# A change to a kernel

A Trainium2 kernel in raw Bass. Each change is traced through the code before it is run; then its result is given, and at the end why.

## The inputs

From the reference program:

~~~python
D_MODEL = 1024
BATCH = 1
SEQ = 512
DEPTH = 1
RET_HEADS = 4
RET_DK = 256
RET_DV = 512
RET_QK = RET_HEADS * RET_DK
RET_V = RET_HEADS * RET_DV
RET_CHUNK = 128
ROPE_BASE = 10000.0
LRU_WIDTH = 1536
LRU_BLOCKS = 8
LRU_BLOCK = LRU_WIDTH // LRU_BLOCKS
CONV_WIDTH = 4
LRU_C = 8.0
N_GROUPS = 4
EXPERTS_PER_GROUP = 8
N_EXPERTS = N_GROUPS * EXPERTS_PER_GROUP
TOP_K = 2
D_EXPERT = 512
MOE_ROWS = 128
IN_WIDTHS = (RET_QK, RET_QK, RET_V, RET_V, LRU_WIDTH, LRU_WIDTH, 2 * D_MODEL)
LN_EPS = 1e-5
DEEPNORM_ALPHA = (2.0 * DEPTH) ** 0.25
DEEPNORM_BETA = (8.0 * DEPTH) ** -0.25
kernel_name = 'hybrid_retention_rglru_hmoe_deepnorm'
~~~

The reference program's inputs, by name, type and shape:

~~~text
x: float32 [1, 512, 1024]
w_in: float32 [1, 1024, 11264]
b_merge: float32 [1, 2048]
conv_w: float32 [1, 4, 1536]
conv_b: float32 [1, 1536]
w_rg_r: float32 [1, 8, 192, 192]
b_rg_r: float32 [1, 1536]
w_rg_i: float32 [1, 8, 192, 192]
b_rg_i: float32 [1, 1536]
lru_lambda: float32 [1, 1536]
w_ret_o: float32 [1, 2048, 1024]
w_lru_o: float32 [1, 1536, 1024]
w_out: float32 [1, 1024, 1024]
ln1_g: float32 [1, 1024]
ln1_b: float32 [1, 1024]
w_group: float32 [1, 1024, 4]
b_group: float32 [1, 4]
w_exp_router: float32 [1, 1024, 32]
b_exp_router: float32 [1, 32]
w_e_gate: float32 [1, 32, 1024, 512]
w_e_up: float32 [1, 32, 1024, 512]
w_e_down: float32 [1, 32, 512, 1024]
ln2_g: float32 [1, 1024]
ln2_b: float32 [1, 1024]
~~~

## The kernel

This version passes the check below. Parts that the changes do not touch are left out, as marked.

~~~python
from contextlib import ExitStack
import numpy as np
import concourse.bass as bass
from concourse import mybir
F32 = mybir.dt.float32
F32R = mybir.dt.float32r
BF16 = mybir.dt.bfloat16
I32 = mybir.dt.int32
ALU = mybir.AluOpType
ACT = mybir.ActivationFunctionType
AX = mybir.AxisListType.X
ds = bass.ds
P = 128
TOKENS, D = 512, 1024
TT = TOKENS // P
KD = D // P
# ... lines 17 to 19 left out
GROUPS, PER_GROUP, EXPERTS, FE = 4, 8, 32, 512
OFF_Q, OFF_K, OFF_V = 0, HEADS * DK, 2 * HEADS * DK
OFF_G = OFF_V + HEADS * DV
OFF_U = OFF_G + HEADS * DV
OFF_GATE = OFF_U + WIDTH
OFF_MERGE = OFF_GATE + WIDTH
EPS = 1e-5
ALPHA = 2.0 ** 0.25
ROWS = 64
BLOCKS = TOKENS // ROWS
MAX_OVERFLOW = (2 * TOKENS) // ROWS - 1
# ... lines 31 to 36 stand in the diff
U_GREC = U_LRU + 24
U_LO = U_GREC + 8
U_QK0 = U_LO + 16
U_HEAD = U_QK0 + 4
U_LAST = U_HEAD + 48
U_GRET = U_LAST + 8
U_RET3 = U_GRET + 8
U_OUT = U_RET3 + 4
U_END = U_OUT + 8
MRING = 21
M_END = 6 * EXPERTS
LAST = EXPERTS - 1
def gu_unit(e):
    return 6 * e - 2 if e else 0
# ... lines 51 to 63 left out
class Steps:
    def __init__(self, eng, sem):
        self.eng, self.sem, self.done, self.more = eng, sem, 0, 0
    def __call__(self, ins):
        ins.then_inc(self.sem, 1)
        self.done += 1
    def wait(self):
        self.eng.wait_ge(self.sem, self.done + self.more)
    def enter(self, i, per):
        self.more, self.start, self.per = i * per, self.done, per
    def leave(self, times):
        assert self.done - self.start == self.per, (self.done - self.start, self.per)
        self.more, self.done = 0, self.start + self.per * times
def layer(nc, io, out):
    ctx = ExitStack()
    with ctx:
# ... lines 80 to 83 left out
        def sem(name):
            return ctx.enter_context(nc.semaphore(name))
        bank = ctx.enter_context(nc.psum_tensor("bank", [P, 8, 512], F32))
# ... lines 87 to 90 left out
        x_rows = at("x_rows", 144, [P, TT, D])
# ... lines 92 to 114 left out
        wo_hi = at("wo_hi", 0, [P, 2, KD, D // 2], F32R)
        wo_lo = [at("wo_lo0", 144, [P, KD, D // 2], F32R), at("wo_lo1", 128, [P, KD, D // 2], F32R)]
        ln1 = at("ln1", 32, [P, 2, D])
        x2 = at("x2", 64, [P, TT, D])
        x2_t = at("x2_t", 192, [P, 2, D])
        m_raw = [at(f"m_raw{n}", kb, [P, 2048]) for n, kb in enumerate((80, 88, 96, 104, 112, 120, 40, 48, 56, 0, 8, 144, 152, 160, 168, 176, 184, 16, 24, 32, 192))]
        xe = at("xe", 128, [P, KD, ROWS])
        gu_sb = at("gu_sb", 130, [P, FE])
        pick = at("pick", 132, [P, TOKENS], F32R)
        y_hi, y_lo = at("y_hi", 134, [P, D // 2], F32R), at("y_lo", 140, [P, D // 2], F32R)
        xg = at("xg", 136, [P, D])
        silu = at("silu", 200, [P, FE // P, ROWS])
        ht, ht_last = at("ht", 201, [P, FE // P, ROWS]), at("ht_last", 202, [P, FE // P, ROWS])
        iota_t = at("iota_t", 142, [P, TOKENS])
        pick_last = at("pick_last", 130, [P, TOKENS], F32R)
        y_hi_last, y_lo_last = at("y_hi_last", 136, [P, D // 2], F32R), at("y_lo_last", 138, [P, D // 2], F32R)
        lists_w = at("lists_w", 203, [P, LIST_COLS], I32)
        bank_x = bank[:, 4, :].rearrange("p (k n) -> p k n", n=ROWS)
        bank_t = bank[:, 5, :].rearrange("p (k n) -> p k n", n=P)
        ln2 = at("ln2", 40, [P, 2, D])
        c = [204.25]
        def small(name, cols, dt=F32, size=4):
            t = at(name, c[0], [P, cols], dt)
            c[0] += (cols * size + 31) // 32 * 32 / 1024
            return t
        ident = small("ident", P)
# ... lines 141 to 146 left out
        stats, mv = small("stats", 12 * TT), small("mv", 2)
        scale_v = small("scale_v", 3)
# ... lines 149 to 165 left out
        slot_i, red, res = rt("slot_i", 32, I32), rt("red", 4), rt("res", 64)
        assert rt_kb[0] <= 204.25
        ids, ids_w = at("ids", 128, [P, 2 * TT, 32]), at("ids_w", 129, [P, 2 * TT, 32])
        hot_r = at("hot_r", 130, [P, 2 * TT, ROWS])
        masked = at("masked", 132, [P, TT * 32])
        prod, mem = at("prod", 132, [P, 2 * TT, 32]), at("mem", 133, [P, 2 * TT, 32])
        over, over_r, over_s = at("over", 134, [P, OVER]), at("over_r", 135, [P, OVER]), at("over_s", 132, [P, OVER])
        mem_bf = at("mem_bf", 135, [P, TT * 32], BF16)
        ones_bf, tri_bf = at("ones_bf", 140, [P, P], BF16), at("tri_bf", 140.25, [P, P], BF16)
        iota_r, over_c = at("iota_r", 140.5, [P, ROWS]), at("over_c", 140.75, [P, OVER])
# ... lines 176 to 181 stand in the diff
        hi_done, split_done, units_done = sem("hi_done"), sem("split_done"), sem("units_done")
        vec_in, x_in, vec_turned, vec_ready = sem("vec_in"), [sem(f"x_in{t}") for t in range(TT)], sem("vec_turned"), sem("vec_ready")
        ident_ok, xt_turned, xt_hi_ok, xt_split = sem("ident_ok"), sem("xt_turned"), sem("xt_hi_ok"), sem("xt_split")
        lam_e, rate_ok, pads_ok = sem("lam_e"), sem("rate_ok"), sem("pads_ok")
        rg_in, rg_hi_ok, rg_split, rg_done = sem("rg_in"), sem("rg_hi_ok"), sem("rg_split"), sem("rg_done")
        cur_ok, u_out, conv_ok, conv_hi_ok, conv_split = sem("cur_ok"), sem("u_out"), sem("conv_ok"), sem("conv_hi_ok"), sem("conv_split")
        gelu_ok, gates_ok, tanh_ok, decay_ok, sqrt_ok, tail_ok, lru_split = sem("gelu_ok"), sem("gates_ok"), sem("tanh_ok"), sem("decay_ok"), sem("sqrt_ok"), sem("tail_ok"), sem("lru_split")
        grec_ok, lo_ok = sem("grec_ok"), sem("lo_ok")
        tables_in = sem("tables_in")
        roped, qk_hi_ok, qk_split = sem("roped"), sem("qk_hi_ok"), sem("qk_split")
        v_hi_ok, v_split = sem("v_hi_ok"), sem("v_split")
        scored, masked_ok, p_hi_ok, p_split, pv_ok = sem("scored"), sem("masked_ok"), sem("p_hi_ok"), sem("p_split"), sem("pv_ok")
# ... lines 194 to 200 stand in the diff
        dve_steps, pool_steps = sem("dve_steps"), sem("pool_steps")
        list_empty, exp_ok, members_ok, ranked, ovf_ok, ovf_turned, addr_ok = (sem(n) for n in ("list_empty", "exp_ok", "members_ok", "ranked", "ovf_ok", "ovf_turned", "addr_ok"))
        list_set, scattered, lists_in, idx_ok, ovf_ready, x2a_ok = (sem(n) for n in ("list_set", "scattered", "lists_in", "idx_ok", "ovf_ready", "x2a_ok"))
        hot_r_ok, ids_ok, ids_w_ok, first_built, weights_built, first_idx = (sem(n) for n in ("hot_r_ok", "ids_ok", "ids_w_ok", "first_built", "weights_built", "first_idx"))
        first_ready = sem("first_ready")
        m_loaded = [sem(f"m_loaded{k}") for k in range(MRING)]
        m_done = sem("m_done")
        xg_in, xe_turned, xe_ok = sem("xg_in"), sem("xe_turned"), sem("xe_ok")
        gu_out, gu_turned, m_silu, ht_ok = sem("gu_out"), sem("gu_turned"), sem("m_silu"), sem("ht_ok")
        pick_ok, yhi_ok, ylo_ok, z_made, z_added = sem("pick_ok"), sem("yhi_ok"), sem("ylo_ok"), sem("z_made"), sem("z_added")
        ovf_in, cur_w_ok, marks = sem("ovf_in"), sem("cur_w_ok"), sem("marks")
        pe_marks, x_idx_set = sem("pe_marks"), sem("x_idx_set")
        ln2_in = sem("ln2_in")
        f_var, f_std, f_ok, stored = (sem(n) for n in ("f_var", "f_std", "f_ok", "stored"))
        w_in = io["w_in"][0].rearrange("(k p) n -> p k n", p=P)
# ... lines 216 to 223 stand in the diff
        def row(v):
            return v.rearrange("a n -> (a n)").partition_broadcast(P)
        block = ctx.enter_context(nc.Block())
        @block.sync
        def _(sp):
            def load(u, dst_cols, src, k):
                sp.wait_ge(split_done, u.n + 1)
                dst = raw[:, u.slot, 0:dst_cols].rearrange("p (k n) -> p k n", k=k)
                sp.dma_start(dst, src).then_inc(loaded[u.slot], 16)
# ... lines 233 to 236 left out
            for name, r, n in vectors:
                src = io[name][0]
                src = src.rearrange("k (t p) -> (k t) p", p=P) if name == "conv_w" else src.rearrange("(t p) -> t p", p=P)
                sp.dma_start(vec_rows[r:r + n, :], src).then_inc(vec_in, 16)
            def load_gates(s):
                sp.wait_ge(rg_split, s + 1)
                for g, w in enumerate((io["w_rg_r"][0], io["w_rg_i"][0])):
# ... lines 244 to 259 left out
            for k in range(KD):
                load_cols(Unit(U_GREC, k), OFF_MERGE + D + P * k)
# ... lines 262 to 271 left out
                         else w_in[:, 2 * j:2 * j + 2, OFF_V + h * DV:OFF_V + h * DV + DV], 2)
                for j in range(4):
                    load_cols(u.ahead(4 + j), h * DV + (OFF_G + P * j))
            def load_ret(h, u):
                for j in range(4):
                    rows = w_ret[:, ds(4 * h, 4), 256 * j:256 * j + 256] if not isinstance(h, int) else w_ret[:, 4 * h:4 * h + 4, 256 * j:256 * j + 256]
                    load(u.ahead(j), 1024, rows, 4)
            sp.wait_ge(lru_split, WT + 3)
            sp.wait_ge(conv_split, WT)
            sp.dma_start(rope[:, :, :], io["rope"].rearrange("a p n -> p a n")).then_inc(tables_in, 16)
# ... lines 282 to 291 stand in the diff
                load_qk(h + 1, Unit(U_HEAD, 8, h, 16))
                load_ret(h, Unit(U_HEAD, 12, h, 16))
            load_vg(HEADS - 1, Unit(U_LAST))
            for k in range(KD):
                load_cols(Unit(U_GRET, k), OFF_MERGE + P * k)
            load_ret(HEADS - 1, Unit(U_RET3))
            for k in range(KD):
                u = Unit(U_OUT, k)
                sp.wait_ge(split_done, u.n + 1)
                sp.dma_start(raw[:, u.slot, :], w_out[k]).then_inc(loaded[u.slot], 16)
# ... lines 302 to 308 stand in the diff
                if n == 9:
                    sp.wait_ge(proj_ok, TT)
                if n == 13:
                    sp.wait_ge(proj_ok, 2 * TT)
                if n == 19:
                    sp.wait_ge(x2_ok, TT)
                if n == 20:
                    sp.wait_ge(routed, TT)
                if n >= MRING:
                    sp.wait_ge(m_done, n + 1 - MRING)
                sp.dma_start(m_raw[n % MRING][:, :].rearrange("p (k n) -> p k n", k=src.shape[1]), src).then_inc(m_loaded[n % MRING], 16)
            def expert(w, e, k0, k1):
# ... lines 321 to 328 stand in the diff
            load_gate_up(0)
            for e in range(LAST):
                load_gate_up(e + 1)
# ... lines 332 to 338 stand in the diff
            with sp.If(n_over > 0):
                sp.wait_ge(scattered, 16 * 16)
                for half in (0, ROWS):
                    sp.dma_start(lists[half:half + ROWS, :], list_dram.rearrange("(p n) a -> p (n a)", p=ROWS)).then_inc(lists_in, 16)
                    sp.dma_start(lists_w[half:half + ROWS, :], list_w_dram.rearrange("(p n) a -> p (n a)", p=ROWS)).then_inc(lists_in, 16)
                with sp.Fori(0, MAX_OVERFLOW) as j:
                    with sp.If(n_over > j):
                        e = sp.value_load(ovf_row[0:1, ds(j + 16, 1)], min_val=0, max_val=EXPERTS - 1)
# ... lines 347 to 354 stand in the diff
            for t in range(TT):
                sp.wait_ge(f_ok, t + 1)
                sp.dma_start(out_view[t], x2[:, t, :]).then_inc(stored, 16)
            sp.wait_ge(stored, 16 * TT)
        @block.gpsimd
        def _(pool):
            steps = Steps(pool, pool_steps)
            pool.memset(ident[:, :], 0.0).then_inc(ident_ok, 1)
            pool.wait_ge(ident_ok, 1)
            pool.affine_select(out=ident[:, :], in_=ident[:, :], compare_op=ALU.not_equal, fill=1.0, base=0,
# ... lines 365 to 368 left out
            pool.dma_start(list_dram.rearrange("(p n) a -> p (n a)", p=P), lists[:, 0:ROWS * LIST_COLS // P]).then_inc(list_empty, 16)
            pool.dma_start(list_w_dram.rearrange("(p n) a -> p (n a)", p=P), lists[:, 0:ROWS * LIST_COLS // P]).then_inc(list_empty, 16)
            pool.wait_ge(ret_out, 8 * HEADS)
            for k in range(KD):
# ... lines 373 to 375 left out
                pool.tensor_tensor(acc[:, k, :], acc[:, k, :], merge[:, k, :], ALU.add).then_inc(acc_ok, 1)
# ... lines 377 to 381 left out
            pool.iota(iota_r[:, :], pattern=[[1, ROWS]], base=0, channel_multiplier=0, allow_small_or_imprecise_dtypes=True)
# ... lines 383 to 385 left out
            pool.memset(xg[:, :], 0.0)
# ... lines 387 to 391 left out
            def gather_rows(idx):
                pool.indirect_dma_start(xg[0:ROWS, :], None, x2_dram, bass.IndirectOffsetOnAxis(ap=idx, axis=0),
# ... lines 394 to 396 left out
            for e in range(EXPERTS):
                if e:
                    pool.wait_ge(xe_turned, e)
                gather_rows(first_x[0:ROWS, e:e + 1])
            pool.wait_ge(ovf_ready, 1)
            n_over = pool.value_load(ovf_row[0:1, 32:33], min_val=0, max_val=MAX_OVERFLOW)
            with pool.If(n_over > 0):
# ... lines 404 to 410 left out
                with pool.Fori(0, MAX_OVERFLOW) as j:
                    with pool.If(n_over > j):
# ... lines 413 to 415 left out
                        pool.tensor_copy(x_idx[0:ROWS, :], lists[0:ROWS, ds(col, 1)]).then_inc(x_idx_set, 1)
                        pool.wait_ge(x_idx_set, j + 1)
                        pool.sem_inc(idx_ok, 1)
                        gather_rows(x_idx[0:ROWS, :])
        @block.scalar
        def _(act):
            def copy(dst, src):
                return act.activation(dst, src, ACT.Copy)
# ... lines 424 to 442 left out
            act.activation(cur[:, 12:24], cur[:, 0:12], ACT.Exp, scale=-1.0).then_inc(lam_e, 1)
# ... lines 444 to 449 left out
            def tail_decay(s, b):
                act.wait_ge(lru_split, 3 * s + 3)
                for j in range(3):
                    act.wait_ge(gates_ok, 6 * s + 2 * j + 1 + 6)
                    act.activation(s_t[:, j, :], r_t[:, j, :], ACT.Tanh, scale=cur_rate[:, 6 * b + j:6 * b + j + 1]).then_inc(tanh_ok, 1)
                for j in range(3):
                    act.wait_ge(tanh_ok, 3 * s + j + 1 + 3)
                    act.activation(r_t[:, j, :], r_t[:, j, :], ACT.Exp, scale=cur_rate[:, 6 * b + 3 + j:6 * b + 4 + j]).then_inc(decay_ok, 1)
                for j in range(3):
                    act.activation(s_t[:, j, :], s_t[:, j, :], ACT.Sqrt).then_inc(sqrt_ok, 1)
            def evict_u(s, b, j, u):
# ... lines 461 to 464 left out
                act.activation(conv[:, j, :], bank[:, j, :], ACT.Identity, bias=cur_v[:, b, 4, j:j + 1],
                               scale=cur_v[:, b, 3, j:j + 1]).then_inc(u_out, 1)
# ... lines 467 to 530 left out
            def act_vg(h, u):
# ... lines 532 to 549 left out
                for t in range(TT):
                    act.wait_ge(var_ok, 4 * h + t + 1)
                    act.activation(scale_v[:, 0:1], mv[:, 1:2], ACT.Sqrt).then_inc(std_ok, 1)
                    act.wait_ge(rstd_ok, 4 * h + t + 1)
                    act.activation(normed[:, t, :], bank[:, t, :], ACT.Identity, bias=scale_v[:, 2:3], scale=scale_v[:, 1:2]).then_inc(normed_ok, 1)
# ... lines 555 to 587 left out
            def x2t_out(t):
                act.wait_ge(x2_ok, t + 1)
                act.dma_start(x2_dram[t * P:(t + 1) * P, :], x2[:, t, :]).then_inc(x2_stored, 16)
# ... lines 591 to 596 left out
            for t in range(TT):
                if t:
                    x2t_out(t - 1)
                act.wait_ge(x2_var, t + 1)
                act.activation(scale_v[:, 0:1], mv[:, 1:2], ACT.Sqrt).then_inc(x2_std, 1)
# ... lines 602 to 605 left out
            for t in range(TT):
                act.activation(x2[:, t, :], x2[:, t, :], ACT.Copy, scale=ALPHA).then_inc(x2a_ok, 1)
            def xe_out(s):
                act.wait_ge(xe_turned, s + 1)
                copy(xe[:, :, :], bank_x[:, :, :]).then_inc(xe_ok, 1)
            def finished(n):
                act.wait_ge(m_done, n + 1)
            def gu_evict(n):
                finished(n + 3)
                copy(gu_sb[:, :].rearrange("q (h b p) -> q h b p", b=2, p=P),
                     bank[:, 0, :].rearrange("q (h p b) -> q h b p", b=2, p=P)).then_inc(gu_out, 1)
            def silu_part(s):
                act.wait_ge(gu_turned, s + 1)
# ... lines 619 to 625 stand in the diff
            act.wait_ge(ovf_ready, 1)
            silu_part(0)
            act.wait_ge(first_ready, 1)
            for e in range(LAST - 1):
                gu_evict(gu_unit(e + 1))
                xe_out(e + 2)
                y_high(down_unit(e), 1, y_hi, first_w[:, e:e + 1])
                silu_part(e + 1)
            gu_evict(gu_unit(LAST))
            silu_part(LAST)
# ... lines 636 to 648 left out
            for t in range(TT):
                act.wait_ge(f_var, t + 1)
                act.activation(scale_v[:, 0:1], mv[:, 1:2], ACT.Sqrt).then_inc(f_std, 1)
        @block.vector
        def _(dve):
            step = Steps(dve, dve_steps)
            def tt(dst, a, b, op):
                return dve.tensor_tensor(dst, a, b, op)
            def sub(dst, a, b_r):
                return dve.tensor_tensor(dst, a, b_r.bitcast(F32), ALU.subtract)
# ... lines 659 to 688 left out
            step(dve.tensor_scalar(q, e, 2.0, None, ALU.add))
# ... lines 690 to 697 left out
            for k in range(8, 0, -1):
                step.wait()
                step(dve.scalar_tensor_tensor(q, q, 1.0 / (2 * k + 1), s2, ALU.add, ALU.mult))
            step.wait()
            step(dve.scalar_tensor_tensor(q, q, 1.0, s, ALU.add, ALU.mult))
            step(dve.tensor_scalar(neg, neg, 0.0, 4.0, ALU.max, ALU.mult))
            step.wait()
            dve.scalar_tensor_tensor(rate[:, :], q, 8.0, neg, ALU.mult, ALU.add).then_inc(rate_ok, 1)
            dve.wait_ge(rate_ok, 1)
            def tail(s, j):
# ... lines 708 to 712 left out
                step(dve.scalar_tensor_tensor(sq, r, 1.0, sq, ALU.add, ALU.mult))
# ... lines 714 to 716 left out
                step(dve.tensor_tensor_scan(sq, r, iv, 0.0, ALU.mult, ALU.add))
# ... lines 718 to 720 left out
            def lru_parts(s):
# ... lines 722 to 724 left out
                for j in range(3):
                    k = 3 * s + j
                    at_k = slice(k, k + 1) if isinstance(k, int) else ds(k, 1)
# ... lines 728 to 731 left out
            def conv_tile(s, b, j):
                dve.wait_ge(u_out, 3 * s + j + 1)
                for tap in (2, 1):
                    step(dve.scalar_tensor_tensor(conv[:, j, :], u_ext[:, j, tap:tap + TOKENS], cur_v[:, b, tap, j:j + 1],
                                                  conv[:, j, :], ALU.mult, ALU.add))
                    step.wait()
                dve.scalar_tensor_tensor(conv[:, j, :], u_ext[:, j, 0:TOKENS], cur_v[:, b, 0, j:j + 1],
                                         conv[:, j, :], ALU.mult, ALU.add).then_inc(conv_ok, 1)
# ... lines 740 to 800 left out
            def rotate(h, a):
                cos, sin = rope[:, 0, :], rope[:, 1, :]
                for x, (f, g, op) in enumerate(((cos, sin, ALU.subtract), (sin, cos, ALU.add))):
# ... lines 804 to 860 left out
            def moments(parts, var, std, rstd, n):
# ... lines 862 to 865 left out
                step(dve.bn_aggr(mv[:, :], stats[:, 0:6 * len(parts)]))
                step.wait()
                dve.tensor_scalar(mv[:, 1:2], mv[:, 1:2], EPS, None, ALU.add).then_inc(var, 1)
                dve.wait_ge(std, n)
                step(dve.reciprocal(scale_v[:, 1:2], scale_v[:, 0:1]))
                step.wait()
                dve.scalar_tensor_tensor(scale_v[:, 2:3], mv[:, 0:1], -1.0, scale_v[:, 1:2], ALU.mult, ALU.mult).then_inc(rstd, 1)
# ... lines 873 to 876 left out
            with dve.Fori(0, HEADS - 1) as h:
# ... lines 878 to 880 left out
                for j in range(4):
# ... lines 882 to 884 left out
                    for k in (2 * j, 2 * j + 1):
                        dve.wait_ge(ret_out, 8 * h + k + 1)
                        tt(acc[:, k, :], acc[:, k, :], bank[:, 4 + k % 4, :], ALU.add).then_inc(ret_out, 1)
# ... lines 888 to 895 left out
            def split_out_lo(n):
# ... lines 897 to 900 left out
                else:
                    for half in range(2):
                        last = sub(wo_lo[half][:, n - U_OUT, :], raw[:, u.slot, 512 * half:512 * half + 512], wo_hi[:, half, n - U_OUT, :])
                    last.then_inc(split_done, 1)
            nxt = U_RET3 + 3
            dve.wait_ge(gret_ok, KD)
            for j in range(4):
# ... lines 908 to 912 left out
                for k in pair:
                    dve.wait_ge(acc_ok, k + 1)
                    tt(g_ret[:, k, :], g_ret[:, k, :], bank[:, 4 + k % 4, :], ALU.mult).then_inc(ret_out, 1)
                for k in pair:
                    dve.wait_ge(ret_out, 8 * HEADS + k + 1)
                    tt(acc[:, k, :], acc[:, k, :], g_ret[:, k, :], ALU.add).then_inc(merged, 1)
                for k in pair:
                    dve.wait_ge(mrg_hi_ok, k + 1)
                    sub(mrg_lo[:, k, :], acc[:, k, :], mrg_hi[:, k, :]).then_inc(mrg_split, 1)
            dve.wait_ge(res_in, 16)
# ... lines 923 to 939 stand in the diff
                    dve.wait_ge(proj_ok, n)
                    z = x2[:, t, 512 * half:512 * half + 512]
                    dve.scalar_tensor_tensor(z, z, ALPHA, bank[:, t, :], ALU.mult, ALU.add).then_inc(z_ok, 1)
# ... lines 943 to 950 stand in the diff
            step(tt(lg, bank[:, 6, 0:TT * 36].rearrange("p (t n) -> p t n", t=TT),
                    b_rt[:, :].unsqueeze(1).to_broadcast([P, TT, 36]), ALU.add))
            step.wait()
            def wide(ap, n):
                return ap.unsqueeze(2).to_broadcast([P, TT, n])
            def first_max(vals, n, iota, best, hot):
                v3 = vals
                h3 = hot.rearrange("p (t n) -> p t n", t=TT)
                step(dve.tensor_reduce(best, v3, AX, ALU.max))
# ... lines 960 to 972 left out
            step(tt(exps.rearrange("p (t n) -> p t n", t=TT), lg[:, :, 0:4], wide(best_g, 4), ALU.subtract))
            m4 = masked[:, :].rearrange("p (t g e) -> p t g e", t=TT, g=GROUPS)
            hg = hot_g[:, :].rearrange("p (t g) -> p t g", t=TT)
            def per_group(ap):
                return ap.unsqueeze(3).to_broadcast([P, TT, GROUPS, PER_GROUP])
            step(tt(m4, lg[:, :, 4:36].rearrange("p t (g e) -> p t g e", g=GROUPS), per_group(hg), ALU.mult))
            step.wait()
            e3 = e8[:, :].rearrange("p (t e) -> p t e", t=TT)
            step(dve.tensor_reduce(e3, m4.rearrange("p t g e -> p t e g"), AX, ALU.add))
            step.wait()
            first_max(e3, PER_GROUP, iota_e, best_1, hot_1[:, :])
            step(dve.scalar_tensor_tensor(e8[:, :], hot_1[:, :], -3.0e38, e8[:, :], ALU.mult, ALU.add))
            step.wait()
            first_max(e3, PER_GROUP, iota_e, best_2, hot_2[:, :])
            tt(diff, best_2, best_1, ALU.subtract).then_inc(exp_ok, 1)
            for k, hot in enumerate((hot_1, hot_2)):
                step(tt(mem[:, TT * k:TT * k + TT, :].rearrange("p t (g e) -> p t g e", g=GROUPS), per_group(hg),
                        hot[:, :].rearrange("p (t e) -> p t e", t=TT).unsqueeze(2).to_broadcast([P, TT, GROUPS, PER_GROUP]), ALU.mult))
            step.wait()
            mem_t = mem_bf[:, :].rearrange("p (t e) -> p t e", t=TT)
            tt(mem_t, mem[:, 0:TT, :], mem[:, TT:2 * TT, :], ALU.add).then_inc(members_ok, 1)
# ... lines 994 to 997 left out
            step(dve.tensor_reduce(red[:, :], exps.rearrange("p (t n) -> p t n", t=TT), AX, ALU.add))
            step.wait()
            step(dve.scalar_tensor_tensor(red[:, :], diff, 1.0, red[:, :], ALU.add, ALU.mult))
# ... lines 1001 to 1011 left out
            step(dve.tensor_reduce(af[:, 0:8], prod[:, :, :], AX, ALU.add))
            step.wait()
            tt(hot_r[:, :, :], iota_r[:, :].unsqueeze(1).to_broadcast([P, 2 * TT, ROWS]), per_pick(af[:, 0:8], ROWS), ALU.is_equal).then_inc(hot_r_ok, 1)
# ... lines 1015 to 1017 left out
            dve.tensor_scalar(first_x[0:ROWS, :], bank[0:ROWS, 3, 0:EXPERTS], float(NO_ROW), None, ALU.add).then_inc(first_idx, 1)
            step(dve.tensor_scalar(first_t[:, :], bank[:, 3, 0:EXPERTS], float(NO_ROW), None, ALU.add))
# ... lines 1020 to 1023 left out
            step(dve.tensor_reduce(af[:, 8:16], prod[:, :, :], AX, ALU.add))
            step.wait()
            rows_log, cols_log, exp_log = (n.bit_length() - 1 for n in (ROWS, LIST_COLS, EXPERTS))
# ... lines 1027 to 1029 left out
            step(dve.tensor_scalar(in_blk, si, ROWS - 1, cols_log, ALU.bitwise_and, ALU.logical_shift_left))
            step(dve.tensor_scalar(blk, si, rows_log, exp_log, ALU.logical_shift_right, ALU.logical_shift_left))
            step.wait()
            step(tt(si, in_blk, blk, ALU.add))
            step.wait()
            dve.scalar_tensor_tensor(addr[:, :], af[:, 8:16], -float(EXPERTS), si, ALU.add, ALU.add).then_inc(addr_ok, 1)
            total = bank[:, 7, 128:160]
            for b in range(BLOCKS - 1):
                step(dve.tensor_scalar(over[:, 32 * b:32 * b + 32], total, float(ROWS * (b + 1)), None, ALU.is_gt))
# ... lines 1039 to 1041 left out
            step(dve.tensor_tensor_scan(over_r[:, :], over[:, :], over_s[:, :], 0.0, ALU.add, ALU.add))
            step.wait()
            step(dve.tensor_copy(ovf_row[:, 32:33], over_r[:, OVER - 1:OVER]))
            step(tt(over_s[:, :], over_r[:, :], over[:, :], ALU.subtract))
# ... lines 1046 to 1049 left out
            step.wait()
            dve.tensor_reduce(ovf_col[:, :], over_s[:, :], AX, ALU.add).then_inc(ovf_ok, 1)
            dve.wait_ge(ovf_turned, 1)
            step(dve.tensor_copy(ovf_row[0:1, 0:16], bank[0:1, 7, 256:272]))
            step.wait()
            dve.tensor_scalar(ovf_row[0:1, 16:32], ovf_row[0:1, 0:16], EXPERTS - 1, None, ALU.bitwise_and).then_inc(ovf_ready, 1)
            def build_pick(dst, t_col):
                dve.tensor_scalar(dst[:, :], iota_t[:, :], t_col, None, ALU.is_equal).then_inc(pick_ok, 1)
            def h_part(s, dst):
                dve.wait_ge(m_silu, s + 1)
# ... lines 1060 to 1066 stand in the diff
                    if not first:
                        dve.wait_ge(z_added, a + (t - 3))
                    z = x2[:, t, :].rearrange("p (b n) -> p b n", b=2)
                    tt(z, z, bank[:, 2:4, :] if t % 2 == 0 else bank[:, 6:8, :], ALU.add).then_inc(z_added, 1)
            dve.wait_ge(consts_ok, 1)
            step.wait()
            h_part(0, ht)
            dve.wait_ge(x2a_ok, TT)
            for e in range(LAST - 1):
# ... lines 1076 to 1092 left out
                        col = dve.value_load(ovf_row[0:1, ds(j, 1)], min_val=0, max_val=LIST_COLS - 1)
                        dve.tensor_copy(cur_t[:, :], lists[:, ds(col, 1)]).then_inc(cur_w_ok, 1)
                        dve.tensor_copy(cur_w[:, :], lists_w[:, ds(col, 1)].bitcast(F32)).then_inc(cur_w_ok, 1)
                        dve.wait_ge(cur_w_ok, 2 * j + 2)
                        build_pick(pick, cur_t[:, 0:1])
                        h_part(j + EXPERTS, ht)
                        y_low(j + EXPERTS, 1, y_lo, y_hi, cur_w[:, 0:1])
                        add_z(4 * j + 4 * LAST)
            dve.wait_ge(ln2_in, 32)
            dve.wait_ge(z_added, 4 * LAST)
# ... lines 1103 to 1109 stand in the diff
                n = len(pairs)
                for x, (sh, sl, mh, ml) in enumerate(pairs):
                    pe.matmul(dst, sh, mh, start=first and x == 0, stop=False)
                    pe.matmul(dst, sh, ml, start=False, stop=False)
                    ins = pe.matmul(dst, sl, mh, start=False, stop=last and x == n - 1)
                return ins
            def ready(u):
                pe.wait_ge(split_done, u.n + 1 + RING)
            def cols_unit(u, b, splitting=False):
                ready(u)
                for k in range(KD):
                    if splitting:
                        pe.wait_ge(xt_split, k + 1)
                    last = products(bank[:, b, :], [(w_hi[:, u.slot, P * k:P * k + P], w_lo[:, u.slot, P * k:P * k + P],
                                                     xt_hi[:, k, :], xt_lo[:, k, :])], k == 0, k == KD - 1)
                last.then_inc(units_done, 1)
# ... lines 1126 to 1135 left out
            pe.transpose(bank[:, 7, 0:V_ROWS], vec_rows[0:V_ROWS, :], ident[0:V_ROWS, 0:V_ROWS]).then_inc(vec_turned, 1)
            for k in range(KD):
                for t in range(TT):
# ... lines 1139 to 1142 left out
                    last = pe.transpose(bank[:, k, P * t:P * t + P], x_rows[:, t, P * k:P * k + P], ident[:, :])
                last.then_inc(xt_turned, 1)
# ... lines 1145 to 1195 left out
            def turn(h):
                pe.wait_ge(normed_ok, 4 * h + 8)
                for j in range(4):
                    pe.wait_ge(silu_ok, 4 * h + j + 1)
                    for t in range(TT):
                        last = pe.transpose(bank[:, 4 + j, P * t:P * t + P], normed[:, t, P * j:P * j + P], ident[:, :])
                    last.then_inc(turned, 1)
            def pe_vg(h, u):
                for m in range(4):
                    ready(u.ahead(m))
                    slot = u.ahead(m).slot
                    for t in range(TT):
                        if m == 0:
                            pe.wait_ge(ret_out, 8 * h + 4 + t + 1)
                        last = products(bank[:, 4 + t, :], [
                            (xt_hi[:, 2 * m + k, P * t:P * t + P], xt_lo[:, 2 * m + k, P * t:P * t + P],
                             w_hi[:, slot, DV * k:DV * k + DV], w_lo[:, slot, DV * k:DV * k + DV]) for k in range(2)], m == 0, m == 3)
                    last.then_inc(units_done, 1)
                pe.wait_ge(qk_split, 4 * h + 4)
                for c_ in range(TT):
                    q0 = P * c_
                    products(bank[:, c_, 0:TOKENS - q0], [(qk_hi[:, 2 + k, q0:q0 + P], qk_lo[:, 2 + k, q0:q0 + P],
# ... lines 1218 to 1227 left out
            def pe_ret(h, u):
                pe.wait_ge(ret_split, 4 * h + 8)
                for j in range(4):
                    ready(u.ahead(j))
                    slot = u.ahead(j).slot
                    for k in (2 * j, 2 * j + 1):
                        if k >= 4:
                            pe.wait_ge(ret_out, 8 * h + k - 3 + 8)
                        last = products(bank[:, 4 + k % 4, :], [
# ... lines 1237 to 1239 left out
                    last.then_inc(units_done, 1)
# ... lines 1241 to 1251 left out
                    pe.wait_ge(gret_ok, k - 3)
                cols_unit(Unit(U_GRET, k), k % 4)
            pe_ret(HEADS - 1, Unit(U_RET3))
            def turn_x2(t):
                pe.wait_ge(x2_ok, t + 1)
                if t:
                    pe.wait_ge(x2t_ok, t)
                for k in range(KD):
                    last = pe.transpose(bank[:, 4 + k // 4, P * (k % 4):P * (k % 4) + P], x2[:, t, P * k:P * k + P], ident[:, :])
# ... lines 1261 to 1267 stand in the diff
                last.then_inc(routed, 1)
            def project(half, t, ks):
                for k in ks:
                    if half == 0 and t == 0:
                        pe.wait_ge(split_done, U_OUT + k + 1 + RING)
                        pe.wait_ge(mrg_split, k + 1)
                    last = products(bank[:, t, :], [
                        (mrg_hi[:, k, P * t:P * t + P], mrg_lo[:, k, P * t:P * t + P],
                         wo_hi[:, half, k, :], wo_lo[half][:, k, :])], k == 0, k == KD - 1)
                if ks[-1] == KD - 1:
                    last.then_inc(proj_ok, 1)
# ... lines 1279 to 1296 left out
            def keep_warm(n):
                for _ in range(n):
                    pe.matmul(bank[:, 1, 0:P], ident[:, :], ident[:, :], start=True, stop=True)
            keep_warm(12)
            pe.wait_ge(members_ok, 1)
            for t in range(TT + 1):
                dst = bank[:, 7, 32 * t:32 * t + 32]
                for k in range(min(t + 1, TT)):
                    last = pe.matmul(dst, tri_bf[:, :] if k == t else ones_bf[:, :], mem_bf[:, 32 * k:32 * k + 32],
                                     start=k == 0, stop=k == min(t, TT - 1))
            last.then_inc(ranked, 1)
# ... lines 1308 to 1311 left out
            for j in range(2 * TT):
                for side in (0, ROWS):
                    last = pe.matmul(bank[side:side + ROWS, 3, 0:EXPERTS], hot_r[:, j, :], ids[:, j, :], start=j == 0, stop=j == 2 * TT - 1)
            last.then_inc(first_built, 1)
            pe.wait_ge(ids_w_ok, 1)
            for j in range(2 * TT):
                for side in (0, ROWS):
                    last = pe.matmul(bank[side:side + ROWS, 6, 256:256 + EXPERTS], hot_r[:, j, :], ids_w[:, j, :], start=j == 0, stop=j == 2 * TT - 1)
            last.then_inc(weights_built, 1)
            def turn_x(s):
                pe.wait_ge(xg_in, 16 * s + 16)
# ... lines 1323 to 1331 stand in the diff
            def gate_up_half(half, gate, up):
                for k in range(4):
                    for side, w in ((0, gate), (ROWS, up)):
                        last = pe.matmul(bank[side:side + ROWS, 0, :], xe[:, 4 * half + k, :], w[:, FE * k:FE * k + FE],
                                         start=half == 0 and k == 0, stop=half == 1 and k == 3)
                        if k == 3:
                            last.then_inc(m_done, 1)
            def gate_up(e, half):
                if half == 0:
                    pe.wait_ge(xe_ok, e + 1)
                    if e:
                        pe.wait_ge(gu_out, e)
                n = gu_unit(e) + 2 * half
                loaded_m(n)
                loaded_m(n + 1)
                gate_up_half(half, m_raw[n % MRING], m_raw[(n + 1) % MRING])
            def turn_gu(s):
# ... lines 1349 to 1351 left out
                for k in range(FE // P):
                    last = pe.transpose(bank_t[:, k, :], gu_sb[:, P * k:P * k + P], ident[:, :])
                last.then_inc(gu_turned, 1)
            def down_half(half, h, b, w):
                for k in range(2):
                    for c_ in range(2):
                        last = pe.matmul(bank[ROWS * c_:ROWS * c_ + ROWS, b, :], h[:, 2 * half + k, :],
                                         w[:, D * k + 512 * c_:D * k + 512 * c_ + 512],
                                         start=half == 0 and k == 0, stop=half == 1 and k == 1)
                last.then_inc(m_done, 1)
            def down(e, h, b):
                pe.wait_ge(ht_ok, e + 1)
                if e and b == 1:
                    pe.wait_ge(ylo_ok, e)
                for half in range(2):
                    n = down_unit(e) + half
                    loaded_m(n)
                    down_half(half, h, b, m_raw[n % MRING])
            def combine(a, tiles, sources, first=False):
                for t in tiles:
                    if not (first and t < 2):
                        pe.wait_ge(z_added, a + (t - 1))
                    for x, (choose, high, low) in enumerate(sources):
                        for y in (high, low):
                            for b in range(2):
                                side = ROWS * b
                                last = pe.matmul(bank[:, (2 if t % 2 == 0 else 6) + b, :], choose[side:side + ROWS, P * t:P * t + P],
                                                 y[side:side + ROWS, :], start=x == 0 and y is high,
                                                 stop=x == len(sources) - 1 and y is low)
                    last.then_inc(z_made, 1)
            def combine_next(e, tiles):
                pe.wait_ge(ylo_ok, e + 1)
# ... lines 1384 to 1391 left out
            pe.transpose(bank[0:1, 7, 256:256 + P], ovf_col[:, :], ident[:, :]).then_inc(ovf_turned, 1)
# ... lines 1393 to 1411 left out
            pe.wait_ge(ylo_ok, LAST + 1)
# ... lines 1413 to 1416 left out
            with pe.If(n_over > 0):
                with pe.Fori(0, MAX_OVERFLOW) as j:
                    with pe.If(n_over > j):
# ... lines 1420 to 1423 left out
                        pe.wait_ge(ovf_in, 96 * j + 96)
                        for half in range(2):
                            gate_up_half(half, m_raw[2 * half], m_raw[2 * half + 1])
                        turn_gu(s)
                        pe.wait_ge(ht_ok, s + 1)
                        pe.wait_ge(ylo_ok, s)
                        for half in range(2):
                            down_half(half, ht, 1, m_raw[4 + half])
                        pe.wait_ge(ylo_ok, s + 1)
                        pe.wait_ge(pick_ok, s + 1)
                        combine(4 * j + 4 * LAST, range(TT), [(pick, y_hi, y_lo)])
_INS = ['x', 'w_in', 'b_merge', 'conv_w', 'conv_b', 'w_rg_r', 'b_rg_r', 'w_rg_i', 'b_rg_i', 'lru_lambda', 'w_ret_o',
        'w_lru_o', 'w_out', 'ln1_g', 'ln1_b', 'w_group', 'b_group', 'w_exp_router', 'b_exp_router', 'w_e_gate',
        'w_e_up', 'w_e_down', 'ln2_g', 'ln2_b']
def _tables():
    half = DK // 2
# ... lines 1440 to 1446 left out
def kernel(**inputs):
# ... lines 1448 to 1450 left out
    arrays, io = {}, {}
# ... lines 1452 to 1454 left out
    for name, value in given.items():
        a = np.ascontiguousarray(value)
        arrays[f"in_{name}_dram"] = a
        io[name] = nc.dram_tensor(f"in_{name}_dram", a.shape, mybir.dt.from_np(a.dtype), kind="ExternalInput").ap()
    out = nc.dram_tensor("out_0_dram", (1, TOKENS, D), F32, kind="ExternalOutput").ap()
    layer(nc, io, out)
    r = _run(nc, [arrays], core_ids=[0])
    return r.results[0]["out_0_dram"]
~~~

## The check

Each version is built for the chip and then run in the instruction-level simulator with its race detector on. The run must end, and the outputs must be finite and agree with the reference within bounds. A version can fail by a data race, a semaphore race, a deadlock, NaN or inf, wrong values, a read of memory that it has not written, or a refusal by the build. The simulator fills memory that was never written with NaN and refuses most reads of bytes that still belong to an earlier tile.

## Change 1, to the kernel above

~~~diff
--- before.py
+++ after.py
@@ -31,6 +31,11 @@
 LIST_COLS = BLOCKS * EXPERTS
 OVER = (BLOCKS - 1) * EXPERTS
 NO_ROW = 4096
+NEAR = 4
+def by_rows(ap):
+    return ap.rearrange("q (a p b) -> q a b p", p=P, b=NEAR)
+def stored_rows(ap):
+    return ap.rearrange("q (a b p) -> q a b p", p=P, b=NEAR)
 V_CONV_W, V_CONV_B, V_BR, V_BI, V_LAM, V_MERGE, V_ROWS = 0, 48, 60, 72, 84, 96, 112
 RING = 4
 U_LRU = 0
@@ -176,6 +181,8 @@
         addr_f, val_f = at("addr_f", 141.625, [P, 16]), at("val_f", 141.6875, [P, 8])
         part, ovf_col = at("part", 141.71875, [P, 1]), at("ovf_col", 141.75, [P, 1])
         x2_dram = nc.dram_tensor("x2_dram", [TOKENS, D], F32).ap()
+        ln1_b_rows = nc.dram_tensor("ln1_b_rows", [1, D], F32).ap()
+        ln2_g_rows = nc.dram_tensor("ln2_g_rows", [1, D], F32).ap()
         list_dram = nc.dram_tensor("list_dram", [ROWS * LIST_COLS, 1], I32).ap()
         list_w_dram = nc.dram_tensor("list_w_dram", [ROWS * LIST_COLS, 1], I32).ap()
         loaded = [sem(f"weights_loaded{k}") for k in range(RING)]
@@ -194,7 +201,7 @@
         silu_ok, var_ok, std_ok, rstd_ok, normed_ok = sem("silu_ok"), sem("var_ok"), sem("std_ok"), sem("rstd_ok"), sem("normed_ok")
         turned, retf_ok, ret_hi_ok, ret_split, ret_out = sem("turned"), sem("retf_ok"), sem("ret_hi_ok"), sem("ret_split"), sem("ret_out")
         gret_ok, acc_ok, merged, mrg_hi_ok, mrg_split = sem("gret_ok"), sem("acc_ok"), sem("merged"), sem("mrg_hi_ok"), sem("mrg_split")
-        ln1_in, res_in = sem("ln1_in"), sem("res_in")
+        ln1_in, res_in, ln_ordered = sem("ln1_in"), sem("res_in"), sem("ln_ordered")
         proj_ok, z_ok, x2_var, x2_std, x2_ok = (sem(n) for n in ("proj_ok", "z_ok", "x2_var", "x2_std", "x2_ok"))
         x2_turned, x2t_ok, routed, x2_stored = sem("x2_turned"), sem("x2t_ok"), sem("routed"), sem("x2_stored")
         router_in, consts_ok = sem("router_in"), sem("consts_ok")
@@ -216,8 +223,8 @@
         w_lru = io["w_lru_o"][0].rearrange("(k p) n -> p k n", p=P)
         w_ret = io["w_ret_o"][0].rearrange("(k p) n -> p k n", p=P)
         w_out = io["w_out"][0].rearrange("(k p) n -> k p n", p=P)
-        w_gate = io["w_e_gate"][0].rearrange("e (a p b) n -> p e a (b n)", p=P, b=2)
-        w_up = io["w_e_up"][0].rearrange("e (a p b) n -> p e a (b n)", p=P, b=2)
+        w_gate = io["w_e_gate"][0].rearrange("e (a p b) n -> p e a (b n)", p=P, b=NEAR)
+        w_up = io["w_e_up"][0].rearrange("e (a p b) n -> p e a (b n)", p=P, b=NEAR)
         w_down = io["w_e_down"][0].rearrange("e (h p b) n -> p e h (b n)", p=P, b=2)
         x_view = io["x"][0].rearrange("(t p) d -> t p d", p=P)
         out_view = out[0].rearrange("(t p) d -> t p d", p=P)
@@ -282,10 +289,14 @@
             sp.dma_start(decay[:, :, :], io["decay"].rearrange("h p n -> p h n")).then_inc(tables_in, 16)
             sp.wait_ge(rg_done, 24 + 6)
             w_rt_v = w_rt[:, :].rearrange("p (k n) -> p k n", k=KD)
-            sp.dma_start(w_rt_v[:, :, 0:GROUPS], io["w_group"][0].rearrange("(k p) n -> p k n", p=P)).then_inc(router_in, 16)
-            sp.dma_start(w_rt_v[:, :, GROUPS:36], io["w_exp_router"][0].rearrange("(k p) n -> p k n", p=P)).then_inc(router_in, 16)
+            for a in range(KD // NEAR):
+                ks, rows_a = slice(NEAR * a, NEAR * a + NEAR), slice(P * NEAR * a, P * NEAR * (a + 1))
+                sp.dma_start(w_rt_v[:, ks, 0:GROUPS], io["w_group"][0][rows_a].rearrange("(p b) n -> p b n", b=NEAR)).then_inc(router_in, 16)
+                sp.dma_start(w_rt_v[:, ks, GROUPS:36], io["w_exp_router"][0][rows_a].rearrange("(p b) n -> p b n", b=NEAR)).then_inc(router_in, 16)
             sp.dma_start(b_rt[:, 0:GROUPS], row(io["b_group"])).then_inc(router_in, 16)
             sp.dma_start(b_rt[:, GROUPS:36], row(io["b_exp_router"])).then_inc(router_in, 16)
+            sp.dma_start(stored_rows(ln1_b_rows), by_rows(io["ln1_b"]), allow_slow_non_contiguous=True).then_inc(ln_ordered, 16)
+            sp.dma_start(stored_rows(ln2_g_rows), by_rows(io["ln2_g"]), allow_slow_non_contiguous=True).then_inc(ln_ordered, 16)
             load_qk(0, Unit(U_QK0))
             with sp.Fori(0, HEADS - 1) as h:
                 load_vg(h, Unit(U_HEAD, 0, h, 16))
@@ -302,7 +313,8 @@
             sp.wait_ge(split_done, U_END + RING)
             sp.wait_ge(units_done, U_OUT + RING)
             sp.dma_start(ln1[:, 0, :], row(io["ln1_g"])).then_inc(ln1_in, 16)
-            sp.dma_start(ln1[:, 1, :], row(io["ln1_b"])).then_inc(ln1_in, 16)
+            sp.wait_ge(ln_ordered, 32)
+            sp.dma_start(ln1[:, 1, :], row(ln1_b_rows)).then_inc(ln1_in, 16)
             sp.dma_start(x2[:, :, :], io["x"][0].rearrange("(t p) d -> p t d", p=P)).then_inc(res_in, 16)
             sp.wait_ge(mrg_split, KD)
             def load_m(n, src):
@@ -321,8 +333,8 @@
                 return w[:, ds(e, 1), k0:k1, :].rearrange("p e k n -> p (e k) n")
             def load_gate_up(e):
                 for half in range(2):
-                    load_m(gu_unit(e) + 2 * half, expert(w_gate, e, 2 * half, 2 * half + 2))
-                    load_m(gu_unit(e) + 2 * half + 1, expert(w_up, e, 2 * half, 2 * half + 2))
+                    load_m(gu_unit(e) + 2 * half, expert(w_gate, e, half, half + 1))
+                    load_m(gu_unit(e) + 2 * half + 1, expert(w_up, e, half, half + 1))
             def load_down(e):
                 for half in range(2):
                     load_m(down_unit(e) + half, expert(w_down, e, half, half + 1))
@@ -332,7 +344,7 @@
                 load_down(e)
             load_down(LAST)
             sp.wait_ge(m_done, M_END - MRING + 4)
-            sp.dma_start(ln2[:, 0, :], row(io["ln2_g"])).then_inc(ln2_in, 16)
+            sp.dma_start(ln2[:, 0, :], row(ln2_g_rows)).then_inc(ln2_in, 16)
             sp.dma_start(ln2[:, 1, :], row(io["ln2_b"])).then_inc(ln2_in, 16)
             sp.wait_ge(ovf_ready, 1)
             n_over = sp.value_load(ovf_row[0:1, 32:33], min_val=0, max_val=MAX_OVERFLOW)
@@ -347,8 +359,8 @@
                         sp.wait_ge(m_done, 6 * j + M_END)
                         for half in range(2):
                             for x, w in enumerate((w_gate, w_up)):
-                                sp.dma_start(m_raw[2 * half + x][:, :].rearrange("p (k n) -> p k n", k=2),
-                                             expert(w, e, 2 * half, 2 * half + 2)).then_inc(ovf_in, 16)
+                                sp.dma_start(m_raw[2 * half + x][:, :].rearrange("p (k n) -> p k n", k=1),
+                                             expert(w, e, half, half + 1)).then_inc(ovf_in, 16)
                         for half in range(2):
                             sp.dma_start(m_raw[4 + half][:, :].rearrange("p (k n) -> p k n", k=1),
                                          expert(w_down, e, half, half + 1)).then_inc(ovf_in, 16)
@@ -619,7 +631,7 @@
                 act.activation(silu[:, :, :], bank_t[:, :, 0:ROWS], ACT.Silu).then_inc(m_silu, 1)
             def y_high(n, b, dst, w):
                 finished(n + 1)
-                act.activation(dst[:, :], bank[:, b, :], ACT.Identity, scale=w).then_inc(yhi_ok, 1)
+                act.activation(stored_rows(dst[:, :]), by_rows(bank[:, b, :]), ACT.Identity, scale=w).then_inc(yhi_ok, 1)
             xe_out(0)
             gu_evict(gu_unit(0))
             xe_out(1)
@@ -923,17 +935,17 @@
             dve.wait_ge(ln1_in, 32)
             def half_stats(t, half):
                 step(dve.bn_stats(stats[:, 12 * t + 6 * half:12 * t + 6 * half + 6], x2[:, t, 512 * half:512 * half + 512]))
-            def layer_norm(t, ln, var, std, ok):
-                xt = x2[:, t, :]
+            def layer_norm(t, ln, mid, mid_out, end, var, std, ok):
                 step.wait()
                 step(dve.bn_aggr(mv[:, :], stats[:, 12 * t:12 * t + 12]))
                 step.wait()
                 dve.tensor_scalar(mv[:, 1:2], mv[:, 1:2], EPS, None, ALU.add).then_inc(var, 1)
-                step(dve.scalar_tensor_tensor(xt, xt, mv[:, 0:1], ln[:, 0, :], ALU.subtract, ALU.mult))
+                z, g = (v.rearrange("q (c n) -> q c n", c=2) for v in (x2[:, t, :], ln[:, 0, :]))
+                step(dve.scalar_tensor_tensor(mid, z, mv[:, 0:1], g, ALU.subtract, ALU.mult))
                 dve.wait_ge(std, t + 1)
                 step(dve.reciprocal(scale_v[:, 1:2], scale_v[:, 0:1]))
                 step.wait()
-                dve.scalar_tensor_tensor(xt, xt, scale_v[:, 1:2], ln[:, 1, :], ALU.mult, ALU.add).then_inc(ok, 1)
+                dve.scalar_tensor_tensor(end(x2[:, t, :]), mid_out, scale_v[:, 1:2], end(ln[:, 1, :]), ALU.mult, ALU.add).then_inc(ok, 1)
             for half in range(2):
                 for t in range(TT):
                     n = TT * half + t + 1
@@ -943,8 +955,9 @@
                     dve.wait_ge(z_ok, n)
                     half_stats(t, half)
                     if half:
-                        layer_norm(t, ln1, x2_var, x2_std, x2_ok)
-            dve.wait_ge(router_in, 64)
+                        mid = bank[:, t::7 - t, :][:, 0:2, :]
+                        layer_norm(t, ln1, mid, mid.rearrange("q c (p b) -> q c b p", b=NEAR), stored_rows, x2_var, x2_std, x2_ok)
+            dve.wait_ge(router_in, 96)
             dve.wait_ge(consts_ok, 1)
             dve.wait_ge(routed, TT)
             lg = logit[:, :].rearrange("p (t n) -> p t n", t=TT)
@@ -1060,7 +1073,8 @@
                 tt(dst[:, :, :], bank_t[:, :, ROWS:P], silu[:, :, :], ALU.mult).then_inc(ht_ok, 1)
             def y_low(s, b, dst, high, w):
                 dve.wait_ge(yhi_ok, s + 1)
-                dve.scalar_tensor_tensor(dst[:, :], bank[:, b, :], w, high[:, :].bitcast(F32), ALU.mult, ALU.subtract).then_inc(ylo_ok, 1)
+                dve.scalar_tensor_tensor(stored_rows(dst[:, :]), by_rows(bank[:, b, :]), w, stored_rows(high[:, :].bitcast(F32)),
+                                         ALU.mult, ALU.subtract).then_inc(ylo_ok, 1)
             def add_z(a, first=False):
                 for t in range(TT):
                     dve.wait_ge(z_made, a + (t + 1))
@@ -1103,7 +1117,9 @@
             for t in range(TT):
                 half_stats(t, 0)
                 half_stats(t, 1)
-                layer_norm(t, ln2, f_var, f_std, f_ok)
+                mid = bank[:, 0:2, :] if t % 2 == 0 else bank[:, 4:6, :]
+                layer_norm(t, ln2, mid, mid.rearrange("q c (b p) -> q c p b", b=NEAR),
+                           lambda v: v.rearrange("q (c p b) -> q c p b", p=P, b=NEAR), f_var, f_std, f_ok)
         @block.tensor
         def _(pe):
             def products(dst, pairs, first=True, last=True):
@@ -1261,7 +1277,7 @@
                 last.then_inc(x2_turned, 1)
             def router(t):
                 pe.wait_ge(x2t_ok, t + 1)
-                pe.wait_ge(router_in, 64)
+                pe.wait_ge(router_in, 96)
                 for k in range(KD):
                     last = pe.matmul(bank[:, 6, 36 * t:36 * t + 36], x2_t[:, t % 2, P * k:P * k + P], w_rt[:, 36 * k:36 * k + 36],
                                      start=k == 0, stop=k == KD - 1)
@@ -1323,9 +1339,8 @@
                 if not (isinstance(s, int) and s == 0):
                     pe.wait_ge(xe_ok, s)
                 pe.sem_inc(pe_marks, 1)
-                rows = xg[0:ROWS, :].rearrange("r (a p b) -> r a b p", p=P, b=2)
                 for k in range(KD):
-                    last = pe.transpose(bank_x[:, k, :], rows[:, k // 2, k % 2, :], ident[0:ROWS, 0:ROWS])
+                    last = pe.transpose(bank_x[:, k, :], xg[0:ROWS, P * k:P * k + P], ident[0:ROWS, 0:ROWS])
                 last.then_inc(xe_turned, 1)
             def loaded_m(n):
                 pe.wait_ge(m_loaded[n % MRING], 16 * (n // MRING + 1))
~~~

### Trace

1. The diff, in order.
- `NEAR = 4`, `by_rows`, `stored_rows`: views of a row as (a p b) or (a b p), both delivered as a, b, p.
- DRAM rows `ln1_b_rows` and `ln2_g_rows`, each [1, 1024]; semaphore `ln_ordered`.
- `w_gate`, `w_up`: b goes from 2 to 4, so a = 2 and (b n) = 2048.
- Router weights: four DMAs instead of two; `router_in` target 96.
- Two permuting DRAM copies; `ln1[:, 1]` and `ln2[:, 0]` are loaded from the new rows.
- `load_gate_up` and the overflow loads take k range `half, half + 1`.
- `y_high`, `y_low`: read PSUM permuted, write in stored order.
- `layer_norm`: the intermediate goes to PSUM `mid`. ln1 uses banks t and 7; ln2 uses banks 0,1 or 4,5.
- `turn_x`: takes straight 128-column slices of `xg`.

2. Does the stored order agree everywhere? Stored position 512a + 128b + p holds true column 512a + 4p + b. `turn_x` block k has a = k//4, b = k%4. Gate weights for half = a hold rows 512a + 4p + b at `w[:, FE*k:]` with k = b, and `xe[:, 4 * half + k, :]` picks the same block. For k = 0 this is rows 0, 4, 8...; for k = 5 it is 512 + 4p + 1; for k = 7 it is 512 + 4p + 3. All match.

3. Router: for a = 1, `ks` = 4..7 and `rows_a` = 512..1023, and `(p b) n -> p b n` puts row 512 + 4p + b in block 4 + b. `turn_x2` block k holds stored columns 128k onward, the same rows. The increments are 2·2·16 + 2·16 = 96, and both waits ask for 96, so no wait is met early.

4. Expert output: bank rows side 0 and 64 hold true columns 0..511 and 512..1023. With 512 columns and b = 4, p = 128, `by_rows` has a = 1. Destination position 128b + p receives column 4p + b, the stored order within the half. `y_low` reads `high` in stored order beside the permuted bank. `add_z` adds this to a stored-order `x2`. The size-1 dim leaves two real free dims on each operand.

5. New DRAM rows: who writes them before they are read? The sync queue issues both copies with `ln_ordered` +16 each, then `sp.wait_ge(ln_ordered, 32)` stands before `row(ln1_b_rows)`. The Trainium skill's DMA page says the full completion count means the data landed; 32 is the full count of both, so sharing the semaphore is sound. The `ln2_g_rows` read comes later on the same queue. The source's last dim steps 4 elements, one descriptor per element, 1024 in all. That is far below 65,535 per engine, and the code passes `allow_slow_non_contiguous=True`. Whether the builder accepts dims 2, 4, 128 there is not shown.

6. ln1 banks. `bank[:, t::7 - t, :]` gives banks 0,7 for t = 0; 1,7 for t = 1; 2,7 for t = 2; 3,7 for t = 3. Could `project` still write bank t? `layer_norm` runs only when `half` is 1, after `dve.wait_ge(proj_ok, n)` with n = 5 + t, and that is the last projection into bank t. Bank 7 was last written by `pe_ret` at k = 7, and DVE read it after a wait. `turn_x2` uses banks 4 and 5, `router` bank 6, and the ranking into bank 7 follows `members_ok`, which DVE raises later. `keep_warm` writes bank 1 and its definition stands after the projections; the lines between (1279 to 1296) are left out, but its printed call precedes only `members_ok` work. The printed lines show no collision.

7. Dependencies inside `layer_norm`. The first op writes `mid` under `step`. The reciprocal is a further step, then `step.wait()` covers both before `mid_out` is read. `x2[:, t, :]` is read by the first op, which that same wait also covers before the stored-order overwrite. Each `mid` is wholly written before the permuted read: [P, 2, 512] fills both banks. Bank 7 is written again for t + 1 only after `dve.wait_ge(z_ok, n)`, and the `z_ok` op of t + 1 is a later Vector instruction than the `x2_ok` op that reads bank 7, so that wait covers the read.

8. ln2 values: z and `ln2[:, 0]` are in stored order, giving `mid` in stored order. `"q c (b p) -> q c p b"` turns it to true order, `end` views `x2` as (c p b), and `ln2[:, 1]` is in true order. Banks 0,1 and 4,5 were used by expert work that PE issued before the final combine, whose `z_made` DVE consumed. Statistics do not depend on column order inside a half. The values are right.

9. Is each new Vector operand legal? The first op takes z and g from SBUF and writes 4-byte PSUM, which is allowed. The second op has one tensor input in PSUM, within the limit of one. Its shape is another matter. For ln1, `mid_out` is [P, 2, 4, 128] with element steps (7 - t)·512, 1 and 4. Does any pair of dims merge? 4·1 is not the c step, and 128·4 = 512 is not the b step, so three free dims remain. For ln2 it is [P, 2, 128, 4] with steps 512, 1, 128, again three.

10. Can `scalar_tensor_tensor` encode three free dims? The Trainium skill's page on DVE scalar operands says that `s3s3d3_tt`, the layout with three 3-D patterns, has no immediates at all. An instruction is 64 bytes. `scalar_tensor_tensor` carries three tensor patterns plus a scalar and two ops, so it needs room that three 3-D patterns leave none of; an encoding with fewer dims per pattern is the likely form. The skill does not state that form outright.

11. Does the kernel already show such a use? The irreducible three-dim operands, such as `hot[:, :]` broadcast with steps 8, 0, 1 for `mem`, go through `tensor_tensor`; `m4` reversed goes through `tensor_reduce`. Printed `scalar_tensor_tensor` uses are flat: `conv[:, j, :]`, `e8[:, :]`, z with 512 columns. The parent therefore supplies no printed line that closes this. The ln1 call at t = 0 would be the first offender, before anything runs.

12. Remaining places: `load_m` with `src.shape[1]` = 1 gives [P, 1, 2048] on both sides. The overflow loads use k = 1 likewise, and six DMAs of 16 still make 96. `y_high` on ScalarE has two real dims.

13. Ranking: order, counts, waits and banks all close. One point stays open: the second `scalar_tensor_tensor` of `layer_norm`, whose permuted PSUM operand needs three free dims with a scalar alongside. If the layout holds only two, the build refuses it on every schedule, ahead of any run. If it is accepted, the riskiest access is the bank 7 half of `mid`, closed by `proj_ok` and by the later `members_ok`. The forecast leans narrowly to a refusal by the build.

Verdict before the run: the build refuses it (chance of passing: 45 in 100).

### Result

The version was refused by the build.

~~~text
ValueError: Unable to balance aps with more than 3 dims for APs ln1_b_rows and in_ln1_b_dram with shapes [1024, 1, 1, 1] and [2, 4, 128, 1]; aps [[1, 1024], [1, 1], [1, 1], [1, 1]] and [[512, 2], [1, 4], [4, 128], [1, 1]]
  line 1475, in kernel: layer(nc, io, out)
  line 234, in layer: @block.sync
  line 298, in _: sp.dma_start(stored_rows(ln1_b_rows), by_rows(io["ln1_b"]), allow_slow_non_contiguous=True).then_inc(ln_ordered, 16)
~~~

## Trying a fix

The message rejects the copy into `ln1_b_rows` (line 298): the destination collapses to one run of 1024, but `by_rows(io["ln1_b"])` keeps [512, 2], [1, 4], [4, 128] and a closing [1, 1]. Stored order has a, b, p, while the source holds a, p, b, so none of the three merges, and with the element dim they make four where three can be balanced. Change 1's copy set this off; `allow_slow_non_contiguous=True` does not lift the limit. The `ln2_g_rows` copy has the same shape. A repair must fix a per DMA: 512 columns leave 4, 128, 1. Four copies then give 64 on `ln_ordered`. The second `scalar_tensor_tensor` of `layer_norm`, step 10's open point, likewise keeps three irreducible free dims in `mid_out`, likely one too many beside a scalar; fixing its half leaves two. The permutation is kept.

~~~diff
--- before.py
+++ after.py
@@ -296,6 +296,8 @@
             sp.dma_start(b_rt[:, 0:GROUPS], row(io["b_group"])).then_inc(router_in, 16)
             sp.dma_start(b_rt[:, GROUPS:36], row(io["b_exp_router"])).then_inc(router_in, 16)
-            sp.dma_start(stored_rows(ln1_b_rows), by_rows(io["ln1_b"]), allow_slow_non_contiguous=True).then_inc(ln_ordered, 16)
-            sp.dma_start(stored_rows(ln2_g_rows), by_rows(io["ln2_g"]), allow_slow_non_contiguous=True).then_inc(ln_ordered, 16)
+            for a in range(KD // NEAR):
+                cols_a = slice(P * NEAR * a, P * NEAR * (a + 1))
+                sp.dma_start(stored_rows(ln1_b_rows[:, cols_a]), by_rows(io["ln1_b"][:, cols_a]), allow_slow_non_contiguous=True).then_inc(ln_ordered, 16)
+                sp.dma_start(stored_rows(ln2_g_rows[:, cols_a]), by_rows(io["ln2_g"][:, cols_a]), allow_slow_non_contiguous=True).then_inc(ln_ordered, 16)
             load_qk(0, Unit(U_QK0))
             with sp.Fori(0, HEADS - 1) as h:
@@ -314,5 +316,5 @@
             sp.wait_ge(units_done, U_OUT + RING)
             sp.dma_start(ln1[:, 0, :], row(io["ln1_g"])).then_inc(ln1_in, 16)
-            sp.wait_ge(ln_ordered, 32)
+            sp.wait_ge(ln_ordered, 64)
             sp.dma_start(ln1[:, 1, :], row(ln1_b_rows)).then_inc(ln1_in, 16)
             sp.dma_start(x2[:, :, :], io["x"][0].rearrange("(t p) d -> p t d", p=P)).then_inc(res_in, 16)
@@ -946,5 +948,8 @@
                 step(dve.reciprocal(scale_v[:, 1:2], scale_v[:, 0:1]))
                 step.wait()
-                dve.scalar_tensor_tensor(end(x2[:, t, :]), mid_out, scale_v[:, 1:2], end(ln[:, 1, :]), ALU.mult, ALU.add).then_inc(ok, 1)
+                for side in range(2):
+                    last = dve.scalar_tensor_tensor(end(x2[:, t, :])[:, side, :, :], mid_out[:, side, :, :], scale_v[:, 1:2],
+                                                    end(ln[:, 1, :])[:, side, :, :], ALU.mult, ALU.add)
+                last.then_inc(ok, 1)
             for half in range(2):
                 for t in range(TT):
~~~

Each DRAM copy now balances over 4, 128 and 1, and the wait asks for all 64 increments. Each closing `layer_norm` instruction has at most two free dims; the `ok` increment on the second covers the first through the engine's order, as the `wo_lo` split already does. The first op and `step.wait()` are unchanged. Remaining risks are the size-1 dim in `y_low`, left-out users of PSUM bank 7, 0 or 1, and a left-out reader of `x2` order. Chance of passing: 75 in 100.

The patched version passed the check.

The run confirms that four copies of 512 columns build and that 64 on `ln_ordered` is right; it was not made on a chip. The patch cures the fault, keeps the permutation and gives up two single copies. "A repair must fix a per DMA" is too strict: fixing b would also leave three dims, the unit dim included. The `scalar_tensor_tensor` split was not tested alone, so its need is unproven.

## Why change 1 failed

The rule comes from the message: the builder balances the two access patterns of a DMA over at most three dims, a trailing unit dim counted, and the non-contiguous flag does not lift that limit. Before the change no DMA permuted these vectors: `row(io["ln1_b"])` and `row(io["ln2_g"])` read each straight through as one run, so there was nothing to balance.

On a chip. The build refuses this version, so no program exists and nothing reaches a chip.

The trace in hindsight. The refusal was forecast from a wrong cause. Steps 9 to 11 and 13 decided for the `scalar_tensor_tensor` operand with three free dims, at which the build never arrived. Step 5 stood at the right line, wrote "dims 2, 4, 128", and left it as "not shown"; step 13 then said "One point stays open", though this second one was open too and was the one that failed. Step 10 rested on a guess about the instruction layout, and step 11 called the ln1 call at t = 0 the first offender, but the build stopped earlier, in the sync block. The patched version no longer has the three-dim form, so its pass does not settle that guess. Steps 6 and 8 leaned partly on left-out lines for the banks of `mid`; the patched version keeps those banks and passed.

To carry over. When a DMA permutes its data, collapse each side's access pattern and count the dims left, the trailing unit dim included: here three unmergeable dims against one flat side could not be balanced within 3, whatever the non-contiguous flag said.
